# A change to a kernel

A Trainium2 kernel in raw Bass. Each change is traced through the code before it is run; then its result is given, and at the end why.

## The inputs

From the reference program:

~~~python
D_MODEL = 1024
BATCH = 1
SEQ = 512
DEPTH = 1
CHUNK = 64
Q_BLOCK = 128
CONV_DIM = D_MODEL // 2
CONV_WIDTH = 3
N_HEADS = 8
NOPE_DIM = 64
ROPE_DIM = 32
V_DIM = 64
Q_LORA = 384
KV_LORA = 256
ROPE_THETA = 10000.0
D_FF = 2816
PLE_DIM = 256
EPS = 1e-6
QK_DIM = NOPE_DIM + ROPE_DIM
SPLIT_SIZES = (CONV_DIM, CONV_DIM, CONV_DIM, Q_LORA, KV_LORA, ROPE_DIM, D_MODEL, D_MODEL)
N_IN = CONV_DIM * 3 + Q_LORA + KV_LORA + ROPE_DIM + 2 * D_MODEL
DEPTH_2 = 2
N_A_LAYERS = DEPTH_2 // 2
N_B_LAYERS = DEPTH_2 - N_A_LAYERS
MEM_LEN = 256
MEM_HEADS = 4
MEM_HEAD_DIM = 64
MEM_W = MEM_HEADS * MEM_HEAD_DIM
MIX_W = D_MODEL
MAIN_W = MIX_W - MEM_W
GLA_HEADS = 4
GLA_DV = MAIN_W // GLA_HEADS
GLA_DK = GLA_DV // 2
GLA_RANK = 16
GLA_GATE_NORM = 16.0
GLA_CHUNK = 16
NSA_HEADS = 12
NSA_GROUPS = 4
NSA_HEAD_DIM = MAIN_W // NSA_HEADS
NSA_REP = NSA_HEADS // NSA_GROUPS
CMP_BLOCK = 32
CMP_STRIDE = 16
CMP_HIDDEN = 128
SEL_BLOCK = 64
SEL_TOPK = 16
WINDOW = 512
Q_BLOCK_2 = 64
def setup_inputs(seed=0):
    out = dict(first_inputs(seed))
    for name, value in second_inputs(seed + 1).items():
        if name != "x":
            out[name + "_2"] = value
    return out
def setup_inputs(seed=0):
    import zlib
    import numpy as np
    out = dict(_drawn_inputs(seed))
    spreads = {}
    factors = {'g_q_lat': 8.0,
     'g_kv_lat': 7.558,
     'b_ffn_conv': 7.341,
     'mem_2': 2.972,
     'norm_mix_2': 8.0,
     'norm_mem_2': 8.0,
     'w_mem_kv_2': 2.954,
     'norm_ffn_2': 8.0,
     'conv_b_2': 8.0,
     'gla_w_gate_up_2': 4.158,
     'gla_b_gate_2': 37.217,
     'gla_out_norm_2': 8.0,
     'kv_norm_2': 24.841,
     'cmp_pos_2': 32.265,
     'cmp_b1_2': 176.815,
     'cmp_b2_2': 200.0,
     'rel_bias_2': 12.988,
     'final_norm_2': 22.89}
    for name, (base, spread) in spreads.items():
        noise = np.random.default_rng([zlib.crc32(name.encode()), seed]).standard_normal(out[name].shape)
        drawn = base * np.exp(spread * noise) if base else spread * noise
        out[name] = jnp.asarray(drawn.astype(out[name].dtype))
    for name, factor in factors.items():
        out[name] = (out[name] * factor).astype(out[name].dtype)
    return out
~~~

## The kernel

This version passes the check below. Parts that the changes do not touch are left out, as marked.

~~~python
from contextlib import ExitStack
import numpy as np
import concourse.bass as bass
from concourse import mybir
P = 128
S = 512
TT = S // P
D = 1024
KD = D // P
EPS = 1e-6
NEG = -1e30
CONV = 512
# ... lines 13 to 15 left out
QK = NOPE + ROPE
ROPE_THETA = 10000.0
F_DIM = 2816
KF_ = F_DIM // P
# ... lines 20 to 22 left out
GH, GDK, GDV, GR = 4, 96, 192, 16
NH, NG, NDH = 12, 4, 64
REP = NH // NG
CMP_B, CMP_S, CMP_H = 32, 16, 128
NCMP = (S - CMP_B) // CMP_S + 1
LP = CMP_B // 2
BUCKETS, MAX_DIST = 32, 128
RING = 4
# ... lines 31 to 33 left out
SW = (1 + 2 + 3 + 4) * P
T_LAG, V_LAG = 7, 8
WIDE = 3
TW = 640
# ... lines 38 to 43 left out
NSA_ORDER = [(REP * (2 * t + g) + r) for t in range(NG // 2) for r in range(REP) for g in range(2)]
def _pack(blocks):
    units, at = [], UNIT
# ... lines 47 to 53 left out
def _cols(w, first, n=P):
# ... lines 55 to 63 left out
def weight_units(a):
    u = []
    def tiles(w, firsts, n=P):
        u.extend(_pack([b for f in firsts for b in _cols(w, f, n)]))
# ... lines 68 to 81 left out
    at = 3 * CONV
# ... lines 83 to 108 left out
    for first in range(2 * nk, 2 * nk + 2 * nv, 256):
        u.extend(_pack(_moving(w, first, 256)))
# ... lines 111 to 113 left out
    nk = NG * NDH
    spread(starts(w, [j * nk + i * P for j in (0, 1, 2, 4) for i in range(2)]))
    for j in (3, 5):
        u.extend(_pack(_moving(w, j * nk, nk)))
    w = a["nsa_w_in_2"][0]
    nq = NH * NDH
    heads = [w[:, NDH * x:NDH * (x + 1)] for x in NSA_ORDER]
# ... lines 121 to 128 stand in the diff
    return np.stack(u)
def _column_layout():
    at, where = 0, {}
    for name, n in [("mix_pre", 8), ("q_lat", 3), ("kv_lat", 2), ("mix_post", 8), ("ffn_pre", 8),
# ... lines 133 to 135 left out
                    ("cb2", 1), ("pos0", LP), ("pos1", LP), ("w2_0", NDH), ("w2_1", NDH),
# ... lines 137 to 143 left out
def columns(a):
    out = np.zeros((P, N_COL), np.float32)
    def put(name, v, step=1, shift=0):
        m = np.asarray(v, np.float32).reshape(-1, P).T
        at = COL[name] + shift
        out[:, at:at + step * m.shape[1]:step] = m
# ... lines 150 to 158 left out
    for name, w, b in (("ffn0", a["conv_ffn_w"][0], a["b_ffn_conv"][0]),
                       ("ffn1", a["conv_w_2"][0], a["conv_b_2"][0]),
                       ("ffn2", a["conv_w_2"][1], a["conv_b_2"][1])):
        for half in range(2):
            part = slice(half * F_DIM, (half + 1) * F_DIM)
# ... lines 164 to 171 left out
        at = COL[f"pos{i}"]
        out[:, at:at + LP] = a["cmp_pos_2"][i].reshape(LP, P).T
        at = COL[f"w2_{i}"]
# ... lines 175 to 233 left out
U_LATENT = 34 + 3 + 2 + 4
U_MEMORY = U_LATENT + 4 + 8 + 4 + U_FFN_UP + U_FFN_DOWN + 2 + 8 + 4 + 11 + 12
U_BRANCH = U_MEMORY + 8 + U_FFN_UP + U_FFN_DOWN + 8 + 4 + 9 + 4
class Count:
    def __init__(self, eng):
        self.eng, self.n, self.loop = eng, {}, None
    def did(self, ins, sem, wait=True):
        ins.then_inc(sem, 1)
        self.n[sem] = self.n.get(sem, 0) + 1
        if wait:
            self.eng.wait_ge(sem, self.at(sem))
    def tell(self, sem):
        self.eng.sem_inc(sem, 1)
        self.n[sem] = self.n.get(sem, 0) + 1
    def at(self, sem):
        n = self.n.get(sem, 0)
        if self.loop is None:
            return n
        i, start, per = self.loop
        return i * per[sem] + n if sem in per else n
# ... lines 254 to 257 left out
        for sem, n in self.n.items():
# ... lines 259 to 262 left out
def build_program(nc, weights, x_t, p_t, mem_t, cols, rws, positions, rel, wgate, consts, chunk, buckets,
# ... lines 264 to 274 left out
    x_at = base[0]
    xhi = fix("xhi", [P, KD, S], F32R)
    xlo = fix("xlo", [P, KD, S], F32R)
# ... lines 278 to 280 left out
    rstd = fix("rstd", [P, S])
# ... lines 282 to 296 left out
    KB = 1024
    arena = -(-base[0] // KB) * KB
    def put(name, shape, at, dt=F32):
        assert arena + at + int(np.prod(shape[1:])) * 4 <= 229344, (name, arena, at)
        return nc.alloc_sbuf_tensor_at(name, shape, dt, offset=arena + at)
# ... lines 302 to 321 left out
    vr = nc.alloc_sbuf_tensor_at("vr", [P, TW], F32, offset=mkt_at)
    s_a = put("s_a", [P, 4, SW], 32 * KB)
    pt_a = put("pt_a", [P, 2, SW], 52 * KB)
# ... lines 325 to 356 left out
    toep = put("toep", [P, NH, S], 12 * KB)
    kn = [put("ks", [P, 2, S], 36 * KB), put("kw", [P, 2, S], 40 * KB)]
    vn = [put("vs", [P, TT, NG * NDH], 44 * KB), put("vw", [P, TT, NG * NDH], 48 * KB)]
    kc = put("kc", [P, 2, 32], 52 * KB)
    gt = put("gt", [P, TT, 3 * NH], 52 * KB + 1280)
    mq2 = put("mq2", [P, 2, S], 86 * KB + 512)
# ... lines 363 to 374 stand in the diff
    acc = ctx.enter_context(nc.psum_tensor("acc", [P, 4, S], F32))
    sc = ctx.enter_context(nc.psum_tensor("sc", [P, 2, S], F32))
    ptp = ctx.enter_context(nc.psum_tensor("ptp", [P, S], F32))
    pv = ctx.enter_context(nc.psum_tensor("pv", [P, S], F32))
# ... lines 379 to 381 left out
    distances = nc.dram_tensor("distances", [NH, P * TW], F32, kind="Internal").ap()
    ident, ones = const[:, 0:P], const[:, P:2 * P]
    def C(name, i=0, n=1, p=slice(None)):
        return col[p, COL[name] + i:COL[name] + i + n]
# ... lines 386 to 392 stand in the diff
             "in_chunk in_p ple_sig gl_raw gl_ln in_masks f_ready gates_raw o_raw oroot_ready "
             "gates_ready hid_raw act_step in_row in_mem0 in_mem1 z_done hi_ready kpe_ready q_copied e_copied fm_ready fh_ready").split()
    sem = {n: ctx.enter_context(nc.semaphore(n)) for n in names}
    loaded = [ctx.enter_context(nc.semaphore(f"w_loaded{j}")) for j in range(RING)]
# ... lines 397 to 399 left out
    def causal(heads, dest, **more):
        offs = [sum(range(i + 1)) * P for i in range(TT)]
        items = [[dict(q=[q(i)], k=k(slice(0, (i + 1) * P)), n=(i + 1) * P, bias=bias[:, S - (i + 1) * P:S],
                       off=offs[i]) for i in range(TT)] for q, k, bias, v in heads]
# ... lines 404 to 407 left out
    def latent_couples():
        for pair in range(HA // 2):
            heads = [(lambda i, hd=hd: qf[0:QK, hd, i * P:(i + 1) * P], lambda w, hd=hd: kf[0:QK, hd, w], chunkm,
# ... lines 411 to 423 left out
    def branch_couples():
        def half(e):
            return slice(e * NDH, (e + 1) * NDH)
        def small(pairs):
            n = len(pairs)
            items, turns = [], []
            for e in range(2):
# ... lines 431 to 434 left out
                first, last = 2 * pairs[0] + e, 2 * pairs[-1] + e + 1
# ... lines 436 to 440 left out
        for pair in range(NH // 2):
# ... lines 442 to 446 left out
            for b in range(2):
                heads = [(lambda i, e=e: qn[half(e), pair, i * P:(i + 1) * P],
                          lambda keys, e=e: kn[b][half(e), t, keys], toep[:, 2 * pair + e, :],
# ... lines 450 to 486 left out
        at = sum(len(x["src"]) for x in c["turns"][0][:k]) * P
        return at, at + len(c["turns"][0][k]["src"]) * P
    def readers(c, k):
        before, (a0, a1) = c["latest"], place(c, k)
# ... lines 491 to 495 left out
        before, x = c["held"], c["items"][e][j]
# ... lines 497 to 500 left out
    plan_a = Plan(latent_couples(), None)
    plan_1 = Plan(memory_couples(mq1, 0), plan_a)
    plan_2 = Plan(list(memory_couples(mq2, 1)) + list(branch_couples()), plan_1)
    block = ctx.enter_context(nc.Block(no_gpsimd_drain=False))
    @block.sync
    def _(sp):
# ... lines 507 to 512 left out
        for j in range(RAW, RING):
            sp.wait_ge(sem["w_split"], j - RAW + 1)
            load(j, j)
        with sp.Fori(1, N_UNITS // RING) as i:
            for j in range(RING):
                sp.wait_ge(sem["w_split"], i * RING + (j - RAW + 1))
                load(i * RING + j, j)
        for unit in range(N_UNITS // RING * RING, N_UNITS):
            sp.wait_ge(sem["w_split"], unit - RAW + 1)
# ... lines 522 to 527 left out
    def _(pool):
        def split(unit, j, turn, used):
            pool.wait_ge(loaded[j], turn)
            if used is not None:
                pool.wait_ge(sem["w_used"], used)
            pool.sem_inc(sem["w_open"], 1)
            nc.gpsimd.tensor_scalar(whi[:, j, :], wraw[:, j % RAW, :], 1.0, 1.0, ALU.mult, ALU.mult).then_inc(sem["w_hi"], 1)
            pool.wait_ge(sem["w_hi"], unit + 1)
            nc.gpsimd.tensor_tensor(wlo[:, j, :], wraw[:, j % RAW, :], plain(whi[:, j, :]),
                                    ALU.subtract).then_inc(sem["w_split"], 1)
# ... lines 538 to 548 left out
        def normalise(plan, s):
            for g in plan.steps():
# ... lines 551 to 553 left out
                pool.wait_ge(sem["r_ready"], (c["item"] + 2 * j) // 2 + 1)
                for e in range(2):
                    x = c["items"][e][j]
                    if c["kind"] == "small":
                        p_ = x["s"].rearrange("p (a b) -> p a b", b=32)
                        r = cst[:, e, 2, 0:TT * x["many"]].unsqueeze(2).to_broadcast([P, TT * x["many"], 32])
# ... lines 560 to 563 left out
                        ins = nc.gpsimd.tensor_scalar(p_, p_, r, c["gate"](j, e) if c["gate"] else 1.0, ALU.mult,
                                                      ALU.mult)
                    ins.then_inc(sem["pn_ready"], 1)
        splits(0, U_LATENT + RING - 1)
        normalise(plan_a, s_a)
# ... lines 569 to 574 stand in the diff
    @block.tensor
    def _(pe):
        t = 0
        un = 0
# ... lines 579 to 582 left out
        def bank(tile, n=S, p=P):
            return acc[0:p, tile % 4, 0:n]
# ... lines 585 to 597 left out
        def spread(x_hi, x_lo, arrivals=None, between=None):
# ... lines 599 to 603 left out
            for k in range(KD):
# ... lines 605 to 608 left out
                for m in range(WIDE):
                    piece = k * WIDE + m
                    if piece % 8 == 0:
                        pe.wait_ge(sem["w_split"], un + 1)
# ... lines 613 to 618 left out
        def stationary(x_hi, x_lo, kts, tiles, n=S, fresh=0, late=None, between=None):
            nonlocal t, un
            piece = 0
            for m in range(tiles):
                open_tile(t)
                for k in range(kts):
                    if piece % 8 == 0:
                        pe.wait_ge(sem["w_split"], un + 1)
                    if m == 0 and k < fresh and (late is None or k == 0 or k > late):
                        pe.wait_ge(sem["x_ready"], xs + (k if late is None else max(k, late)) + 1)
                    if between and m in between and k == kts // 4:
                        between[m]()
                    slot, c = un % RING, piece % 8 * P
                    three(bank(t, n), whi[:, slot, c:c + P], wlo[:, slot, c:c + P], x_hi[:, k, 0:n],
                          x_lo[:, k, 0:n], k == 0, k == kts - 1, piece % 8 == 0 and un > 0,
                          sem["acc_ready"] if k == kts - 1 else None)
                    piece += 1
                    if piece % 8 == 0 or (m == tiles - 1 and k == kts - 1):
                        piece = -(-piece // 8) * 8
                        un += 1
                t += 1
        def stationary_loop(x_hi, x_lo, turns, groups=4, kts=KD, fresh=None):
# ... lines 641 to 643 left out
            with pe.Fori(0, turns) as i:
                for m in range(groups):
                    open_tile(t + m, i * groups + (t + m - 3))
                    for k in range(kts):
                        unit = m * per + k // 8
                        if k % 8 == 0:
                            pe.wait_ge(sem["w_split"], i * (groups * per) + (un + unit + 1))
# ... lines 651 to 658 left out
        def moving(x_hi, x_lo, kts, n, tiles=TT):
# ... lines 660 to 665 left out
                    pe.wait_ge(sem["w_split"], un + 1)
# ... lines 667 to 681 left out
                    pe.wait_ge(sem["w_split"], un + k // 4 + 1)
# ... lines 683 to 699 left out
                pe.wait_ge(sem["o_free"], pairs_done)
            nc.tensor.matmul(pv[:, 0:cols_], ones, sqsum[:, 0:cols_], start=True, stop=True)\
                .then_inc(sem["bc_ready"], 1)
            bc += 1
        def sum_tokens(tiles=TT):
# ... lines 705 to 709 left out
            m.then_inc(sem["bc_ready"], 1)
            bc += 1
        def memory(layer, between):
# ... lines 713 to 716 left out
            for k in range(KD):
                pe.wait_ge(sem["x_ready"], xs + k + 1)
                if k % 2 == 0:
                    pe.wait_ge(sem["w_split"], un + 1)
# ... lines 721 to 723 left out
                first, last = k == 0, k == KD - 1
# ... lines 725 to 737 left out
        def attention(plan, s, pts, between=None):
# ... lines 739 to 743 left out
            def scores(g):
# ... lines 745 to 749 left out
                for e in range(2):
                    item = c["item"] + 2 * j + e
# ... lines 752 to 760 left out
                                m = nc.tensor.matmul(acc[:, (c["item"] + e) % 4, at:at + 32], x["q"][i][h], x["k"][h],
                                                     start=True, stop=True)
                                if h == x["many"] - 1 and i == TT - 1:
                                    m.then_inc(sem["sc_ready"], 1)
# ... lines 765 to 767 left out
                    nc.tensor.matmul(acc[:, (c["item"] + 2 * j + e) % 4, 0:x["n"]], x["q"][0], x["k"], start=True,
                                     stop=True).then_inc(sem["sc_ready"], 1)
            def turn(g):
# ... lines 771 to 773 left out
                for e in range(2):
                    items, x = c["items"][e], c["turns"][e][k]
                    pe.wait_ge(sem["pn_ready"], c["item"] + 2 * (len(items) - 1) + e + 1)
# ... lines 777 to 784 left out
                    for b, a in enumerate(x["src"]):
                        if c["kind"] == "small":
                            o, of = sc[0:x["width"], e, b * P:(b + 1) * P], a
                        else:
                            o, of = sc[:, e, b * P:(b + 1) * P], s[:, 2 * c["slot"] + e, a:a + P]
                        m = nc.tensor.transpose(o, of, ident)
                    m.then_inc(sem["t_ready"], 1)
            def values(g):
# ... lines 793 to 800 left out
                if c["opens"] and k == 0 and pairs_done >= 2:
                    pe.wait_ge(sem["o_free"], pairs_done - 1)
# ... lines 803 to 816 left out
                m.then_inc(sem["pv_done"], 1)
# ... lines 818 to 822 left out
            pe.wait_ge(sem["s_ready"], plan.n["item"])
            pe.wait_ge(sem["act_copied"], plan.n["act"])
            pe.wait_ge(sem["dve_copied"], plan.n["dve"])
        def feed_forward(squared):
# ... lines 827 to 833 left out
            stationary_loop(fhi, flo, KD // 4, kts=KF_,
                            fresh={k: xs + max(k, KF_ - 4) + 1 for k in (0, *range(KF_ - 3, KF_))})
            xs += KF_
            return up
        pe.wait_ge(sem["in_const"], 16)
        spread(xhi, xlo)
        xs += KD
        stationary(xhi, xlo, KD, 1, between={0: lambda: sum_features(KD)})
        stationary_loop(xhi, xlo, 2)
        pe.wait_ge(sem["in_rel"], 16)
        pe.wait_ge(sem["in_bk"], 16)
# ... lines 845 to 850 left out
        stationary(xhi, xlo, KD, 2, between={0: lambda: sum_features(3), 1: lambda: sum_features(2)})
# ... lines 852 to 854 left out
        stationary(lathi[:, 0:3, :], latlo[:, 0:3, :], 3, HA, fresh=3)
        xs += 3
        stationary(lathi[:, 3:5, :], latlo[:, 3:5, :], 2, 4, fresh=2)
        xs += 2
        moving(lathi[:, 3:5, :], latlo[:, 3:5, :], 2, HA * VD)
        stationary(yhi, ylo, KC_, KD)
        pe.wait_ge(sem["qkv_ready"], 2)
        assert un == U_LATENT
        attention(plan_a, s_a, pt_a)
        pe.wait_ge(sem["x_ready"], xs + HA // 2)
# ... lines 865 to 875 stand in the diff
        pe.wait_ge(sem["x_ready"], xs + 2)
        xs += 2
        stationary(p_hi, p_lo, 2, KD, between={1: lambda: sum_features(KD)})
        mark["ple"] = t
        spread(xhi, xlo)
        xs += KD
        stationary(xhi, xlo, KD, 5)
        memory(1, lambda: sum_features(KD))
        spread(xhi, xlo)
        xs += KD
        stationary(xhi, xlo, KD, 1, between={0: lambda: sum_features(KD)})
# ... lines 887 to 897 left out
        for lv in range(1, N_SUMS + 1):
# ... lines 899 to 917 left out
            for hd in range(GH):
                if e_done >= 4:
                    pe.wait_ge(sem["e_free"], e_done - 3)
                if e_done < 4:
                    pe.wait_ge(sem["o_free"], pairs_done)
# ... lines 923 to 974 left out
        spread(xhi, xlo, between={5: lambda: sum_features(KD)})
        xs += KD
        stationary(xhi, xlo, KD, 1)
        sum_tokens()
        stationary(xhi, xlo, KD, 4)
        moving(xhi, xlo, KD, NG * NDH)
        moving(xhi, xlo, KD, NG * NDH)
        pe.wait_ge(sem["x_ready"], xs + 2)
        xs += 2
        spread(xhi, xlo)
        xs += KD
# ... lines 986 to 992 stand in the diff
            m = nc.tensor.transpose(acc[:, t % 4, i * 3 * NH:(i + 1) * 3 * NH],
                                    tmp[0:3 * NH, i * P:(i + 1) * P], ident[0:3 * NH, 0:3 * NH])
        m.then_inc(sem["acc_ready"], 1)
        t += 1
        pe.wait_ge(sem["hid_ready"], 1)
        open_tile(t)
        nc.tensor.matmul(bank(t, NG * NCMP, NDH), C("w2_0", 0, NDH), hid[:, 0, 0:NG * NCMP], start=True,
                         stop=True).then_inc(sem["acc_ready"], 1)
        t += 1
        pe.wait_ge(sem["hid_ready"], 2)
        open_tile(t)
        for g in range(NG):
            m = nc.tensor.matmul(acc[0:NCMP, t % 4, g * NDH:(g + 1) * NDH], hid[:, 1, g * NCMP:(g + 1) * NCMP],
# ... lines 1006 to 1014 stand in the diff
        feed_forward(True)
        sum_features(KD)
        assert un == N_UNITS, un
    @block.vector
    def _(dve):
# ... lines 1020 to 1024 left out
        V = nc.vector
# ... lines 1026 to 1033 left out
        def did(ins):
            n.did(ins, sem["dve_step"])
        def split(hi, lo, src, gain=None):
            if gain is None:
                did(V.tensor_copy(hi, src))
                n.did(V.tensor_tensor(lo, src, plain(hi), ALU.subtract), sem["x_ready"])
            else:
                did(V.tensor_scalar(hi, src, gain, None, ALU.mult))
                n.did(V.scalar_tensor_tensor(lo, src, gain, plain(hi), ALU.mult, ALU.subtract),
                      sem["x_ready"])
        def add_square(first, cols_=S):
# ... lines 1045 to 1059 left out
        def stage(gain, before=None, squares=True, late=False):
# ... lines 1061 to 1070 left out
        def stage_after(y, post, gain, squares=True, meanwhile=None):
            nonlocal his
            for k in range(KD + 1):
                part = (tmp, rstd2)[k % 2][:, :]
                if k < KD:
                    n.did(V.scalar_tensor_tensor(part, y[:, k, :], C(post, k), rstd[:, :], ALU.mult, ALU.mult),
                          sem["dve_step"], False)
# ... lines 1078 to 1085 left out
                if k < KD:
                    dve.wait_ge(sem["dve_step"], n.at(sem["dve_step"]))
                    n.did(V.tensor_tensor(h[:, k, :], h[:, k, :], part, ALU.add), sem["src_ready"], False)
# ... lines 1089 to 1095 left out
        def residual(k):
            ins = V.tensor_tensor(h[:, k, :], h[:, k, :], take(), ALU.add)
            give(ins)
            n.tell(sem["src_ready"])
        def gather_down(y):
            for k in range(KD):
                give(V.tensor_copy(y[:, k, :], take()))
                n.tell(sem["src_ready"])
# ... lines 1104 to 1106 left out
        def feed_forward(which):
            factor(rstd[:, :])
            did(V.memset(u[:, :, 0:2], 0.0))
            per = {sem["acc_free"]: 4, sem["u_ready"]: 4, sem["dve_step"]: 4, sem["c_ready"]: 4,
# ... lines 1111 to 1113 left out
            with dve.Fori(0, KF_ // 2) as i:
# ... lines 1115 to 1119 left out
                for pair in range(2):
                    for half in range(2):
                        src = take()
                        give(V.tensor_tensor(u[:, half, 2:], src, rstd[:, :], ALU.mult))
                        n.tell(sem["u_ready"])
                    if pair:
                        low(0)
                    for half in range(2):
# ... lines 1128 to 1131 left out
                        did(V.scalar_tensor_tensor(c, u[:, half, 1:S + 1], w[1], c, ALU.mult, ALU.add))
                        n.did(V.scalar_tensor_tensor(c, u[:, half, 0:S], w[0], c, ALU.mult, ALU.add),
# ... lines 1134 to 1137 left out
            n.leave(KF_ // 2)
            t_add(4 * (KF_ // 2 - 1))
            ffn_seen[0] += KF_ // 2
        ffn_seen = [0]
# ... lines 1142 to 1148 stand in the diff
                    return
                if c["kind"] == "small":
                    return scored_small(c)
                for e in range(2):
                    x, item = c["items"][e][j], c["item"] + 2 * j + e
                    dve.wait_ge(sem["sc_ready"], item + 1)
                    if turned_of(c, j, e):
                        dve.wait_ge(sem["t_ready"], turned_of(c, j, e))
                    n.did(V.tensor_tensor_reduce(s[:, 2 * c["slot"] + e, x["off"]:x["off"] + x["n"]],
# ... lines 1158 to 1173 stand in the diff
            def inverted(g):
                c, j = plan.round(g)
                if c is None:
                    return
                dve.wait_ge(sem["p_ready"], c["item"] + 2 * j + 2)
                if c["kind"] == "rows":
                    n.did(V.reciprocal(stat[:, c["slot"], 2, 2 * j:2 * j + 2], stat[:, c["slot"], 1, 2 * j:2 * j + 2]),
                          sem["r_ready"], False)
# ... lines 1182 to 1187 left out
                for e in range(2):
                    r = cst[:, e, 2, 0:many].rearrange("p (t h) -> p t h", t=TT)
                    ins = V.tensor_tensor(r, r, gt[:, :, c["items"][e][0]["heads"]], ALU.mult)
                    n.did(ins, sem["r_ready" if e else "dve_step"], not e)
            def copied(g):
# ... lines 1193 to 1196 left out
                dve.wait_ge(sem["t_ready"], c["turn"] + 2 * k + 2)
                if c["kind"] == "small":
                    to, of = x["to"][0:x["width"], :], sc[0:x["width"], 1, :]
                else:
                    c0, c1 = place(c, k)
                    if readers(c, k):
                        dve.wait_ge(sem["pv_done"], readers(c, k))
                    to, of = pts[:, 1, c0:c1], sc[:, 1, 0:c1 - c0]
                n.did(V.tensor_copy(to, of), sem["dve_copied"], False)
            def output(g):
# ... lines 1207 to 1209 left out
                dve.wait_ge(sem["pv_done"], c["pv"] + k + 1)
                hi, lo, tile = c["dest"]
                of = pvs[c["pair"] % 2]
# ... lines 1213 to 1215 left out
                n.tell(sem["o_free"])
# ... lines 1217 to 1255 left out
            dve.wait_ge(sem["yh_ready"], i + 1)
# ... lines 1257 to 1261 left out
            n.tell(sem["prod_ready"])
# ... lines 1263 to 1265 left out
            dve.wait_ge(sem["tap_ready"], i + 1)
            did(V.scalar_tensor_tensor(c, prod[:, 1:S + 1], C("conv_a", 3 * i + 1), c, ALU.mult, ALU.add))
            did(V.scalar_tensor_tensor(c, prod[:, 0:S], C("conv_a", 3 * i), c, ALU.mult, ALU.add))
            n.did(V.tensor_tensor(c, c, tmp[:, :], ALU.mult), sem["y_ready"])
# ... lines 1270 to 1274 left out
        n.tell(sem["vr_ready"])
# ... lines 1276 to 1294 left out
        for first, count, gain, root in ((0, 3, "q_lat", rstd2), (3, 2, "kv_lat", rstd3)):
# ... lines 1296 to 1308 left out
            n.did(V.tensor_tensor(qf[rot, i, :], a[rot, :], cs[rot, :], ALU.mult), sem["dve_step"], False)
# ... lines 1310 to 1315 left out
            n.did(V.tensor_scalar(kf[0:NOPE, 2 * i, :], a[0:NOPE, :], -QK ** -0.5, None, ALU.mult), sem["dve_step"], False)
# ... lines 1317 to 1320 left out
        n.tell(sem["qkv_ready"])
# ... lines 1322 to 1326 left out
        t0 = t
        def mixed_low(i):
            dve.wait_ge(sem["mh_ready"], i + 1)
# ... lines 1330 to 1336 left out
            n.did(V.tensor_tensor(a, a, sg[:, i, :], ALU.add), sem["mix_ready"])
# ... lines 1338 to 1340 left out
        dve.wait_ge(sem["dist_out"], 16)
# ... lines 1342 to 1389 left out
        def take_half():
            nonlocal halves
            to = vg if halves < 6 else gg
# ... lines 1393 to 1397 left out
        for lv in range(1, N_SUMS + 1):
# ... lines 1399 to 1416 left out
            for hd in range(GH):
                dve.wait_ge(sem["f_ready"], GH * (lv - 1) + hd + 1)
                if lv <= LEVELS:
                    half = 2 ** (lv - 1)
                    def part(x, late):
                        v = x[0:GDK, hd, :].rearrange("p (n b) -> p n b", b=2 * half)
                        return v[:, :, half:2 * half] if late else v[:, :, 0:half]
                    n.did(V.tensor_tensor(part(fb, True), part(fb, True), part(qg, True), ALU.mult),
                          sem["dve_step"], False)
                    n.did(V.tensor_tensor(part(fb, False), part(fb, False), part(kg, False), ALU.mult),
                          sem["g_ready"], False)
                elif lv == LEVELS + 1:
                    n.did(V.tensor_copy(decay[0:GDK, TT * hd:TT * hd + TT], fb[0:GDK, hd, P - 1:S:P]),
                          sem["dve_step"], False)
# ... lines 1431 to 1437 left out
        n.tell(sem["gates_raw"])
        for i in range(TT):
            give(V.tensor_copy(kout[:, i, :], take(P, GH * GDK)))
            n.tell(sem["kout_ready"])
        def og_norm(i):
# ... lines 1443 to 1445 left out
            for hd in range(GH):
                vcols = slice(hd * GDV, (hd + 1) * GDV)
                n.did(V.scalar_tensor_tensor(o_g[:, i, vcols], o_g[:, i, vcols], ro[:, hd:hd + 1],
                                             gg[:, i, vcols], ALU.mult, ALU.mult),
                      sem["og_ready" if hd == GH - 1 else "dve_step"], False)
        for i in range(TT):
            for hd in range(GH):
                vcols = slice(hd * GDV, (hd + 1) * GDV)
                give(V.tensor_copy(o_g[:, i, vcols], take(P, GDV)))
                n.tell(sem["o_raw"])
                if i < TT - 1:
# ... lines 1457 to 1462 left out
                    n.tell(sem["st_ready"])
# ... lines 1464 to 1467 left out
            for to in ([0, 1], [2], [3], [])[i]:
                gates = gg[:, to, :].rearrange("p (h d) -> p h d", d=GDV)
                n.did(V.tensor_tensor(gates, gates, row[:, ROW["onorm"]:ROW["onorm"] + GDV].unsqueeze(1)
                                      .to_broadcast([P, GH, GDV]), ALU.mult), sem["dve_step"], False)
        def og_out(i):
            nonlocal his
            for first, last in ((0, 4), (4, 6)):
                a = take(P, (last - first) * P).rearrange("p (c n) -> p c n", n=P)
                to = slice(i * P, (i + 1) * P)
# ... lines 1477 to 1480 left out
                n.tell(sem["x_ready"])
# ... lines 1482 to 1486 left out
        softmaxes(plan_1, s_1, pt_1)
        for k in range(KD):
            residual(k)
            if k:
                add_square(k == 1)
        stage("nffn1", squares=False, late=True)
# ... lines 1493 to 1525 stand in the diff
            give(V.scalar_tensor_tensor(qn[:, i, :], take(), -NDH ** -0.5, rstd[:, :], ALU.mult, ALU.mult))
# ... lines 1527 to 1539 stand in the diff
            rr = slice(g % 2 * NDH, g % 2 * NDH + NDH)
            ins = V.tensor_scalar(kc[rr, g // 2, 0:NCMP], a[:, g * NCMP:(g + 1) * NCMP],
                                  C("cb2", p=slice(0, NDH)), None, ALU.add)
            if g < NG - 1:
                did(ins)
            else:
                give(ins)
        n.tell(sem["kc_ready"])
        did(V.memset(vcw[:, :, :].rearrange("p a b -> p (a b)"), 0.0))
        a = take(NCMP, NG * NDH).rearrange("p (g d) -> p g d", d=NDH)
        for pair in range(NH // 2):
            at, g = pair % 4 * 32, pair // REP * 2
            ins = V.tensor_tensor(vcw[at:at + NCMP, 2 * pair:2 * pair + 2, :], a[:, g:g + 2, :],
                                  row[0:NCMP, ROW["cb2r"]:ROW["cb2r"] + NDH].unsqueeze(1)
                                  .to_broadcast([NCMP, 2, NDH]), ALU.add)
            if pair < NH // 2 - 1:
# ... lines 1556 to 1566 stand in the diff
                add_square(k == 1)
        stage("nffn2", squares=False, late=True)
        feed_forward("ffn2")
        for k in range(KD):
            residual(k)
# ... lines 1572 to 1574 left out
        factor(rstd[:, :])
# ... lines 1576 to 1579 left out
    def _(act):
# ... lines 1581 to 1585 left out
        A = nc.scalar
        def load(to, what, name):
            act.dma_start(to, what).then_inc(sem[name], 16)
        def did(ins):
            n.did(ins, sem["act_step"])
        def warm(func):
            did(A.activation(spare[:, :], C("eps"), func))
        def square(what):
# ... lines 1594 to 1596 left out
            n.did(A.activation(sq[:, sqs % 2, 0:what.shape[-1]], what, ACT.Square), sem["sq_ready"])
# ... lines 1598 to 1610 left out
        def squares(tiles, arrived=None):
# ... lines 1612 to 1619 left out
        def root(to, count):
            nonlocal bc
            warm(ACT.Sqrt)
            act.wait_ge(sem["bc_ready"], bc + 1)
# ... lines 1624 to 1647 left out
        def softmaxes(plan, s, pts, between=None):
            def raised(g):
                c, j = plan.round(g)
                if c is None:
                    return
                for e in range(2):
                    x, item = c["items"][e][j], c["item"] + 2 * j + e
                    act.wait_ge(sem["s_ready"], item + 1)
                    if c["kind"] == "small":
                        ins = A.activation(x["s"], x["s"], ACT.Exp, scale=-1.0)
                    else:
                        p_ = s[:, 2 * c["slot"] + e, x["off"]:x["off"] + x["n"]]
                        st_ = stat[:, c["slot"], :, 2 * j + e:2 * j + e + 1]
                        ins = A.activation(p_, p_, ACT.Exp, scale=-1.0, bias=st_[:, 0, :], accum_out=st_[:, 1, :])
                    n.did(ins, sem["p_ready"], False)
            def copied(g):
                c, k = plan.turn(g)
                if c is None:
                    return
                for e in range(2):
                    if c["copy"][k, e][0] != "act":
                        continue
                    x = c["turns"][e][k]
                    act.wait_ge(sem["t_ready"], c["turn"] + 2 * k + e + 1)
                    if c["kind"] == "small":
                        to, of = x["to"][0:x["width"], :], sc[0:x["width"], e, :]
                    else:
                        c0, c1 = place(c, k)
                        if readers(c, k):
                            act.wait_ge(sem["pv_done"], readers(c, k))
                        to, of = pts[:, e, c0:c1], sc[:, e, 0:c1 - c0]
                    n.did(A.activation(to, of, ACT.Copy), sem["act_copied"], False)
            warm(ACT.Exp)
            for g in plan.steps():
                if between and g in between:
                    between[g]()
                copied(g - T_LAG)
                raised(g - 1)
        def tiles(x, count=KD):
            return [x[:, k, :] for k in range(count)]
# ... lines 1688 to 1695 left out
        squares(tiles(h), lambda k: act.wait_ge(in_x[k // 2], 16))
        root(rstd[:, :], D)
        for i in range(KC_):
            act.wait_ge(sem["prod_ready"], i + 1)
            n.did(A.activation(conv[i % 2], prod[:, 2:], ACT.Identity, scale=C("conv_a", 3 * i + 2)), sem["tap_ready"])
            act.wait_ge(sem["y_ready"], i + 1)
            n.did(A.activation(yhi[:, i, :], conv[i % 2], ACT.Copy), sem["yh_ready"])
            if i == 1:
                act.wait_ge(sem["angle_ready"], 1)
                n.did(A.activation(cs[NOPE:P, :], ang[NOPE:P, 0, :], ACT.Sin), sem["sine_ready"])
# ... lines 1706 to 1710 left out
        for i in range(2 * KD):
            act.wait_ge(sem["gate_in"], i + 1)
            n.did(A.activation(sg[:, i, :], sg[:, i, :], ACT.Sigmoid), sem["sig_ready"])
        act.wait_ge(sem["kpe_ready"], 1)
        for i in range(HA):
            did(A.activation(kf[NOPE:QK, i, :], kpe[NOPE:QK, :], ACT.Copy, scale=-QK ** -0.5))
        for i in range(HA):
            tile = mark["q"] + i
            act.wait_ge(sem["acc_ready"], tile + 1)
            n.did(A.activation(qf[0:NOPE, i, :], acc[0:NOPE, tile % 4, :], ACT.Copy), sem["q_copied"], False)
        for i in range(4):
            tile = mark["q"] + HA + i
            act.wait_ge(sem["acc_ready"], tile + 1)
            n.did(A.activation(kf[0:NOPE, 2 * i + 1, P:], acc[NOPE:P, tile % 4, P:], ACT.Copy, scale=-QK ** -0.5),
# ... lines 1725 to 1734 stand in the diff
            act.wait_ge(sem["mix_ready"], i + 1)
            n.did(A.activation(xhi[:, i, :], acc[:, (mark["mix"] + i) % 4, :], ACT.Copy), sem["mh_ready"])
        squares(tiles(mem[0][0]), lambda k: act.wait_ge(sem["in_mem0"], 16))
        root(rstd_m[:, :], D)
        root(rstd_mt[:, :], D)
        squares(tiles(y_o))
        root(rstd[:, :], D)
        highs("ffn_pre")
        root(rstd[:, :], D)
# ... lines 1744 to 1753 left out
        for k in range(KD):
# ... lines 1755 to 1758 left out
            n.did(A.activation(e[:, k, :], acc[:, tile % 4, :], ACT.Copy), sem["e_copied"], False)
        highs(None, False)
        warm(ACT.Sigmoid)
        for k in range(KD + 1):
            if k < KD:
# ... lines 1764 to 1767 left out
                n.did(A.activation(gs[:, k % 2, :], acc[:, tile % 4, :], ACT.Sigmoid), sem["ple_sig"])
# ... lines 1769 to 1775 left out
        flat = "p a b -> p (a b)"
# ... lines 1777 to 1780 left out
        for lv in range(1, N_SUMS + 1):
            for hd in range(GH):
                act.wait_ge(sem["e_ready"], GH * (lv - 1) + hd + 1)
                if lv >= 3:
                    act.wait_ge(sem["acc_ready"], mark["pairs", lv - 2])
                n.did(A.activation(f[lv % 2][0:GDK, hd, :], ebank[hd][0:GDK, :], ACT.Exp), sem["f_ready"])
                n.tell(sem["e_free"])
# ... lines 1788 to 1790 left out
        for i in range(TT):
# ... lines 1792 to 1795 left out
            part = slice(GH * i, GH * (i + 1))
            n.did(A.activation(oroot[:, part], osum[:, part], ACT.Sqrt, scale=1.0 / GDV, bias=C("eps")),
                  sem["oroot_ready"])
        for i in range(TT):
            for first, last in ((0, 4), (4, 6)):
                tile = mark["og"] + 2 * i + first // 4
                act.wait_ge(sem["acc_ready"], tile + 1)
                n.did(A.activation(xhi[:, first:last, i * P:(i + 1) * P],
                                   acc[:, tile % 4, 0:(last - first) * P].rearrange("p (c n) -> p c n", n=P),
                                   ACT.Copy), sem["hi_ready"], False)
# ... lines 1806 to 1812 left out
        act.wait_ge(sem["z_done"], 1)
        act.wait_ge(sem["dist_out"], 16)
        width = TW - 1
        for t in range(NG // 2):
            for g in range(2):
                first = REP * (2 * t + g)
                act.dma_start(toep[:, 2 * REP * t + g:2 * REP * (t + 1):2, :],
                              distances[first:first + REP, P - 1:P - 1 + P * width]
                              .rearrange("h (p n) -> p h n", n=width)[:, :, 0:S]).then_inc(sem["in_toep"], 16)
        nw = NG * NCMP
        for j in range(2):
            act.wait_ge(sem["hid_raw"], j + 1)
            n.did(A.activation(hid[:, j, 0:nw], hid[:, j, 0:nw], ACT.Silu), sem["hid_ready"])
# ... lines 1826 to 1840 stand in the diff
        squares(tiles(h))
        root(rstd[:, :], D)
    ctx.close()
def feature_major(x):
# ... lines 1845 to 1875 left out
~~~

## The check

Each version is built for the chip and then run in the instruction-level simulator with its race detector on. The run must end, and the outputs must be finite and agree with the reference within bounds. A version can fail by a data race, a semaphore race, a deadlock, NaN or inf, wrong values, a read of memory that it has not written, or a refusal by the build. The simulator fills memory that was never written with NaN and refuses most reads of bytes that still belong to an earlier tile.

## Change 1, to the kernel above

~~~diff
--- before.py
+++ after.py
@@ -121,8 +121,8 @@
     spread(starts(np.concatenate(heads, 1), range(0, nq, P)))
     for j in range(2):
         tiles(a["cmp_w1_2"][j], [0])
+    tiles(w[:, [nq + 3 * x + b for b in range(3) for x in NSA_ORDER]], [0], 3 * NH)
     tiles(w, [nq + 3 * NH + i * P for i in range(2)])
-    tiles(w[:, [nq + 3 * x + b for b in range(3) for x in NSA_ORDER]], [0], 3 * NH)
     w = a["w_out_2"][1]
     tiles(np.concatenate([w[NDH * x:NDH * (x + 1)] for x in NSA_ORDER] + [w[NH * NDH:]]), range(0, D, P))
     ffn(a["w_up_2"][1], a["w_down_2"][1])
@@ -363,12 +363,11 @@
     s_2 = put("s_2", [P, 4, SW], 54 * KB)
     pt_2 = put("pt_2", [P, 2, SW], 74 * KB)
     cst = put("cst", [P, 2, 3, 16], 86 * KB)
-    cbias = nc.alloc_sbuf_tensor_at("cbias", [P, TT, NH, 32], F32, offset=x_at + 6 * KB)
     s_c = nc.alloc_sbuf_tensor_at("s_c", [P, 3, S], F32, offset=x_at + 22 * KB)
     vcw = nc.alloc_sbuf_tensor_at("vcw", [P, NH, NDH], F32, offset=u_at)
     pt_c = [sq[:, 0, :], sq[:, 1, :], sqsum[:, :], put("pt_c", [P, S], 84 * KB)[:, :]]
-    z = put("z", [P, NG, S], 12 * KB)
-    zw = put("zw", [P, LP, NG * NCMP], 20 * KB)
+    z = [put(f"z{j}", [P, NG, S], (12 + 8 * j) * KB) for j in range(2)]
+    zw = put("zw", [P, LP, NG * NCMP], 28 * KB)
     zhi = [put(f"zhi{j}", [P, LP, NG * NCMP], at * KB, F32R) for j, at in enumerate((62, 78))]
     zlo = [put(f"zlo{j}", [P, LP, NG * NCMP], at * KB, F32R) for j, at in enumerate((70, 54))]
     hid = sq
@@ -386,7 +385,7 @@
     def plain(ap):
         return ap.bitcast(F32)
     names = ("w_open w_split out_ready out_done w_used w_hi acc_free x_ready acc_ready ss_added rs_ready e_free "
-             "o_free bc_ready sc_ready pn_ready act_copied dve_copied t_ready pv_done r_ready cb_clear cb_ready kc_ready valid_in prod_ready tap_ready y_ready yh_ready mix_ready mh_ready in_rel in_bk in_const "
+             "o_free bc_ready sc_ready pn_ready act_copied dve_copied t_ready pv_done r_ready x_dead sc_clear kc_ready valid_in prod_ready tap_ready y_ready yh_ready mix_ready mh_ready in_rel in_bk in_const "
              "qkv_ready lr_ready in_wg in_sums la_ready e_ready g_ready kout_ready st_ready og_ready "
              "hid_ready gln_ready in_toep dve_step sq_ready src_ready u_ready c_ready a_ready v_ready "
              "s_ready p_ready vr_ready in_col in_pos angle_ready sine_ready dist_out gate_in sig_ready "
@@ -569,6 +568,8 @@
         splits(U_LATENT + RING - 1, U_MEMORY + RING - 1)
         normalise(plan_1, s_1)
         splits(U_MEMORY + RING - 1, U_BRANCH + RING - 1)
+        pool.wait_ge(sem["x_dead"], 1)
+        nc.gpsimd.memset(s_c[:, :, :].rearrange("p a b -> p (a b)"), -NEG).then_inc(sem["sc_clear"], 1)
         pool.wait_ge(sem["valid_in"], 1)
         normalise(plan_2, s_2)
         splits(U_BRANCH + RING - 1, N_UNITS)
@@ -865,11 +866,11 @@
         xs += HA // 2
         mark["mix"] = t
         stationary(yhi, ylo, KC_, KD)
-        stationary(xhi, xlo, KD, 3, fresh=KD)
+        stationary(xhi, xlo, KD, 4, fresh=KD)
         xs += KD
         sum_features(KD, MEM)
         sum_tokens(MEM // P)
-        stationary(xhi, xlo, KD, KD - 3)
+        stationary(xhi, xlo, KD, KD - 4)
         memory(0, lambda: sum_features(KD))
         mark["up0"] = feed_forward(False)
         mark["down0"] = t
@@ -986,7 +987,7 @@
         stationary(xhi, xlo, KD, 3)
         for j in range(2):
             stationary(zhi[j], zlo[j], LP, 1, n=NG * NCMP)
-        stationary(xhi, xlo, KD, 3)
+        stationary(xhi, xlo, KD, 2)
         pe.wait_ge(sem["gln_ready"], 1)
         open_tile(t)
         for i in range(TT):
@@ -1006,9 +1007,11 @@
                                  C("w2_1", 0, NDH), start=True, stop=True)
         m.then_inc(sem["acc_ready"], 1)
         t += 1
+        stationary(xhi, xlo, KD, 1)
         assert un == U_BRANCH
         pe.wait_ge(sem["qkv_ready"], 3)
-        attention(plan_2, s_2, pt_2, {2 * TT: lambda: pe.wait_ge(sem["kc_ready"], 1)})
+        attention(plan_2, s_2, pt_2, {TT: lambda: pe.wait_ge(sem["qkv_ready"], 4),
+                                      2 * TT: lambda: pe.wait_ge(sem["kc_ready"], 1)})
         xs += (NH + MH) // 2
         pe.wait_ge(sem["x_ready"], xs)
         stationary_loop(xhi, xlo, 2)
@@ -1142,7 +1145,7 @@
         def t_add(k):
             nonlocal t
             t += k
-        def softmaxes(plan, s, pts, before_small=None):
+        def softmaxes(plan, s, pts):
             def scored(g):
                 c, j = plan.round(g)
                 if c is None:
@@ -1158,16 +1161,22 @@
                                                  acc[:, item % 4, 0:x["n"]], x["bias"], 1.0, 3e38, ALU.add, ALU.min,
                                                  stat[:, c["slot"], 0, 2 * j + e:2 * j + e + 1]), sem["s_ready"], False)
             def scored_small(c):
-                if before_small and c["pairs"][0] == 0:
-                    before_small()
+                dve.wait_ge(sem["in_toep"], 16 * NG)
+                dve.wait_ge(sem["sc_clear"], 1)
                 for e in range(2):
                     x, item = c["items"][e][0], c["item"] + e
                     many, low = TT * x["many"], cst[:, e, 0, 0:TT * x["many"]]
                     dve.wait_ge(sem["sc_ready"], item + 1)
                     p_ = x["s"].rearrange("p (a b) -> p a b", b=32)
-                    did(V.tensor_tensor(x["s"].rearrange("p (t h b) -> p t h b", t=TT, b=32),
-                                        acc[:, item % 4, 0:x["n"]].rearrange("p (t h b) -> p t h b", t=TT, b=32),
-                                        cbias[:, :, x["heads"], :], ALU.add))
+                    to = x["s"].rearrange("p (t h b) -> p t h b", t=TT, b=32)
+                    of = acc[:, item % 4, 0:x["n"]].rearrange("p (t h b) -> p t h b", t=TT, b=32)
+                    for i in range(TT):
+                        keys = min(NCMP, 7 + 8 * i)
+                        first = S - P + CMP_B - 1 - P * i
+                        n.did(V.tensor_tensor(to[:, i, :, 0:keys], of[:, i, :, 0:keys],
+                                              toep[:, x["heads"], first:first + CMP_S * (keys - 1) + 1:CMP_S], ALU.add),
+                              sem["dve_step"], False)
+                    dve.wait_ge(sem["dve_step"], n.at(sem["dve_step"]))
                     did(V.tensor_reduce(low, p_, AX, ALU.min))
                     n.did(V.tensor_tensor(p_, p_, low.unsqueeze(2).to_broadcast([P, many, 32]), ALU.subtract),
                           sem["s_ready"], False)
@@ -1493,33 +1502,35 @@
         feed_forward("ffn1")
         stage("nkv", residual)
         factor(rstd[:, :])
+        def windows(j):
+            for part in range(2):
+                l0, t0 = part * LP // 2, part * CMP_S
+                win = z[j][:, :, t0:t0 + CMP_S * NCMP].rearrange("p g (c l) -> p l g c", l=CMP_S)[:, 0:CMP_S:2]
+                did(V.tensor_tensor(zw[:, l0:l0 + LP // 2, :].rearrange("p l (g c) -> p l g c", g=NG), win,
+                                    C(f"pos{j}", l0, LP // 2).unsqueeze(2).unsqueeze(3)
+                                    .to_broadcast([P, LP // 2, NG, NCMP]), ALU.add))
+            flat = "p a b -> p (a b)"
+            split(zhi[j][:, :, :].rearrange(flat), zlo[j][:, :, :].rearrange(flat), zw[:, :, :].rearrange(flat))
         for j in range(2):
             for k in range(2):
                 a = take()
                 for g in range(2):
                     rr = slice(g * NDH, (g + 1) * NDH)
-                    did(V.tensor_tensor(z[0:NDH, 2 * k + g, :], a[rr, :], rstd[rr, :], ALU.mult))
-                    ins = V.tensor_tensor(z[NDH:P, 2 * k + g, 0:S - 1], a[rr, 1:], rstd[rr, 1:], ALU.mult)
+                    did(V.tensor_tensor(z[j][0:NDH, 2 * k + g, :], a[rr, :], rstd[rr, :], ALU.mult))
+                    ins = V.tensor_tensor(z[j][NDH:P, 2 * k + g, 0:S - 1], a[rr, 1:], rstd[rr, 1:], ALU.mult)
                     if g == 0:
                         did(ins)
                     else:
                         give(ins)
-            for part in range(2):
-                l0, t0 = part * LP // 2, part * CMP_S
-                win = z[:, :, t0:t0 + CMP_S * NCMP].rearrange("p g (c l) -> p l g c", l=CMP_S)[:, 0:CMP_S:2]
-                did(V.tensor_tensor(zw[:, l0:l0 + LP // 2, :].rearrange("p l (g c) -> p l g c", g=NG), win,
-                                    C(f"pos{j}", l0, LP // 2).unsqueeze(2).unsqueeze(3)
-                                    .to_broadcast([P, LP // 2, NG, NCMP]), ALU.add))
-            flat = "p a b -> p (a b)"
-            split(zhi[j][:, :, :].rearrange(flat), zlo[j][:, :, :].rearrange(flat), zw[:, :, :].rearrange(flat))
-        n.tell(sem["z_done"])
         for j in range(2):
             for k in range(2):
                 give(V.tensor_tensor(kn[j][:, k, :], take(), rstd[:, :], ALU.mult))
         factor(rstd_t[:, :])
         for j in range(2):
+            windows(j)
             for i in range(TT):
                 give(V.tensor_scalar(vn[j][:, i, :], take(P, NG * NDH), rstd_t[:, i:i + 1], None, ALU.mult))
+        n.tell(sem["z_done"])
         nw = NG * NCMP
         stage("nmix1", squares=False)
         for i in range(6):
@@ -1527,13 +1538,14 @@
         for j in range(2):
             give(V.tensor_scalar(hid[:, j, 0:nw], take(P, nw), C("cb1", j), None, ALU.add))
             n.tell(sem["hid_raw"])
-        for i in range(2):
+        def memory_query(i):
             give(V.scalar_tensor_tensor(mq2[:, i, :], take(), -MDH ** -0.5, rstd[:, :], ALU.mult, ALU.mult))
+            n.tell(sem["qkv_ready"])
         give(V.tensor_tensor(tmp[0:3 * NH, :], take(3 * NH), rstd[0:3 * NH, :], ALU.mult))
         n.tell(sem["gln_ready"])
+        memory_query(0)
         give(V.tensor_copy(gt[:, :, :].rearrange("p a b -> p (a b)"), take(P, TT * 3 * NH)))
         n.tell(sem["gates_raw"])
-        n.tell(sem["qkv_ready"])
         did(V.memset(kc[:, :, :], 0.0))
         a = take(NDH, nw)
         for g in range(NG):
@@ -1556,11 +1568,11 @@
                 did(ins)
             else:
                 give(ins)
-        did(V.memset(cbias[:, :, :, :].rearrange("p a b c -> p (a b c)"), -NEG))
-        n.tell(sem["cb_clear"])
+        memory_query(1)
+        n.tell(sem["x_dead"])
         dve.wait_ge(sem["gates_ready"], 2)
         n.did(V.tensor_scalar(gt[:, 0, 0:NH], gt[:, 0, 0:NH], C("valid"), None, ALU.mult), sem["valid_in"])
-        softmaxes(plan_2, s_2, pt_2, lambda: dve.wait_ge(sem["cb_ready"], 1))
+        softmaxes(plan_2, s_2, pt_2)
         for k in range(KD):
             residual(k)
             if k:
@@ -1725,10 +1737,12 @@
                   sem["q_copied"], False)
         act.wait_ge(sem["q_copied"], HA + 4)
         n.tell(sem["qkv_ready"])
-        act.wait_ge(sem["vr_ready"], 1)
-        act.dma_start(distances.rearrange("h (r n) -> h r n", n=TW),
-                      vr[0:NH, :].unsqueeze(1).to_broadcast([NH, P, TW])).then_inc(sem["dist_out"], 16)
-        softmaxes(plan_a, s_a, pt_a)
+        def write_distances():
+            act.wait_ge(sem["vr_ready"], 1)
+            act.wait_ge(sem["w_split"], U_LATENT + RING - 1)
+            act.dma_start(distances.rearrange("h (r n) -> h r n", n=TW),
+                          vr[0:NH, :].unsqueeze(1).to_broadcast([NH, P, TW])).then_inc(sem["dist_out"], 16)
+        softmaxes(plan_a, s_a, pt_a, {TT: write_distances})
         act.wait_ge(sem["pv_done"], plan_a.n["pv"])
         load(mem[0][0][:, :, :], mem_t, "in_mem0")
         for i in range(KD):
@@ -1826,15 +1840,7 @@
         act.wait_ge(sem["gates_raw"], 2)
         n.did(A.activation(gt[:, :, :].rearrange(flat), gt[:, :, :].rearrange(flat), ACT.Sigmoid),
               sem["gates_ready"])
-        def short_bias():
-            act.wait_ge(sem["cb_clear"], 1)
-            act.wait_ge(sem["in_toep"], 16 * NG)
-            for i in range(TT):
-                keys = min(NCMP, 7 + 8 * i)
-                first = S - P + CMP_B - 1 - P * i
-                ins = A.activation(cbias[:, i, :, 0:keys], toep[:, :, first:first + CMP_S * (keys - 1) + 1:CMP_S], ACT.Copy)
-                n.did(ins, sem["cb_ready" if i == TT - 1 else "act_step"])
-        softmaxes(plan_2, s_2, pt_2, {TT + 2: short_bias})
+        softmaxes(plan_2, s_2, pt_2)
         squares(tiles(h))
         root(rstd[:, :], D)
         feed_forward("ffn2", ACT.Silu)
~~~

### Trace

1. Hunks in order.
- Weights: the 36-column gate tile moves ahead of the two memory-query tiles.
- Allocations: `cbias` is removed. `z` becomes two 8 KB buffers at 12 and 20 KB, and `zw` moves from 20 to 28 KB.
- Semaphores: `x_dead` and `sc_clear` replace `cb_clear` and `cb_ready`.
- Pool: a memset of `s_c` after `x_dead`.
- PE: a 3/5 split of eight tiles becomes 4/4. Gate plus first memory query come before the transposes, the second query after the `w2` products. `qkv_ready` 3 and 4 replace a single 3.
- DVE: small scores add `toep` directly. Window building moves after the K tiles. `z_done` and the query evacuations move.
- ACT: the distance DMA moves into `plan_a`'s softmax, and `short_bias` is gone.

2. Weight order against PE and DVE. Each of the three tiles has 8 blocks, one unit. PE now runs `stationary(..., 2)`, which consumes the gate and query 0. It then runs the gate transpose, the two `w2` products and `stationary(..., 1)` for query 1. DVE takes gate (`tmp`), `memory_query(0)`, `gt`, `kc`, `vcw`, `memory_query(1)`. The orders match tile for tile, and `un` still totals `U_BRANCH`.

3. Does the late query deadlock the ring? Pool first runs splits up to unit `U_BRANCH+2`. That unit's slot last held `U_BRANCH-2`, so it needs `w_used` at `U_BRANCH-1`, which PE raises on starting unit `U_BRANCH-1`. That unit is split earlier and needs nothing from the later memset. Only afterwards does Pool wait for `x_dead`. No cycle.

4. Is the memset safe? `s_c` is 3·512·4 = 6 KB at `x_at+22 KB`. `xhi` takes 0–16 KB and `xlo` 16–32 KB, so it covers `xlo[3..5]`. The last PE reader before attention is query 1. `x_dead` follows `take()` in `memory_query(1)`, which waits for that tile's last matmul. The Trainium skill's TensorE page states that matmuls start and complete in program order, so the earlier readers are finished too. The DVE writes of `xlo` were waited for through `x_ready`. The operand is F32 SBUF, legal on GpSimd.

5. Does the padding survive until the second small couple? `vcw` uses `pair % 4`, suggesting groups of 4 and 2 pairs. Per `e` they need 512 and 256 columns: 2·512 + 2·256 = 1536, exactly `s_c`. With the first group in rows 0 and 1, the second lies in row 2, on `xlo[5]`. Pair outputs 0 to 3 reach at most `xlo[3]`, which is row 0. Memory outputs belong at tiles 6 and 7. The assignment itself is left out, but the sizes leave no reuse of a padded region.

6. Are the direct adds equal to the old bias? For i = 0: keys 7, first 415, last index 511. For i = 1: keys 15, first 287, last 511. For i = 3: keys 31, first 31, last 511. Shapes are [P, many, keys] on all three operands, using the same `x["heads"]` slice. One input is PSUM, the other SBUF. Formerly the unfilled keys held score + 1e30, which is 1e30 in fp32; now they hold the memset's 1e30. The minimum and exponent are unchanged.

7. Ordering of those adds. `in_toep` is 16·4 = 64, met by four DMAs, two by two, and the wait is for the whole total. `sc_clear` orders the memset. Four `dve_step` increments precede the explicit wait, so `tensor_reduce` sees all four. Later row couples read `toep` after this same DVE wait, so removing `cb_ready` leaves no gap there.

8. The z rearrangement. `z[0]` is 12–20 KB, `z[1]` 20–28, and `zw` is 16·124·4 = 7936 B from 28 KB, ending before `ks` at 36 KB. All sit inside `toep`'s 12–36 KB. The toep DMA waits `z_done`, now told after `windows(1)`, whose final split is waited. Could 28–36 KB still be live when `windows(0)` writes it? That comes after the K takes, later in DVE than the old `z_done`, at which the old kernel already released the DMA onto these bytes; by then ffn1's residual products had been taken. The ACT and DVE stages of ffn1 fed those products. Highest column read in a window is 16 + 480 + 14 = 510; the upper half is written to 510. No unwritten byte.

9. Could the delayed windows stall PE? PE runs z tiles, K tiles and both `moving` calls before waiting `x_ready` at `xs + 2`. DVE's `windows(0)` needs only z, and `windows(1)` follows the first V evacuation. Both splits arrive by that wait, before `stage("nmix1")`. ACT's roots must precede its `z_done` wait, since nothing printed between the toep DMA and the hid activations is a root. No cycle appears.

10. Query readiness and banks. `memory_query(0)` tells count 3 and `memory_query(1)` count 4. A memory couple has TT = 4 rounds, so the second starts at g = 4, where PE waits 4. At attention's start the gate, `kc`, `vcw` and query 1 tiles may all be unread, filling four banks. Do scores overwrite them? Formerly `kc` and `vcw` could be unread in two banks while the first four items use all four banks, and neither `qkv_ready` 3 nor the printed waits covered those. The guarding lines of `scores` or `attention` are left out. If they count freed tiles through `t`, the extra tiles are covered; a guard tuned to two banks would not be. This stays open.

11. The 4/4 split. Four outputs fit four banks. The fourth opens when the last mix tile is freed, and `fresh=KD` already requires all mixed splits. DVE's memory statistics therefore need no early drain, and a fifth tile still waits until after both sums. It closes, subject to the sums using banks outside `acc`: `sum_features` uses `pv`, while the body of `sum_tokens` is left out.

12. The distance DMA. At step 4 ACT waits `vr_ready`, told by DVE before its softmaxes, and `w_split ≥ U_LATENT+3`. Pool reaches that before `normalise(plan_a)`, with `w_used` at `U_LATENT-1`, raised before PE enters attention. It depends on no later ACT work. The later `dist_out` waits in DVE and ACT still precede reuse of `vr` and the toep reads.

13. No failure is established. The riskiest access is the memset over `xlo[3..5]`, closed by `n.tell(sem["x_dead"])` after the last query's take. The residual doubt is the unseen bank guard at attention's start, which would show as a data race. The forecast is a pass.

Verdict before the run: it passes the check (chance of passing: 81 in 100).

### Result

The version passed the check. It also gave the right result on a Trainium2 chip.

## Why change 1 passed

A near version deadlocked:

~~~text
DeadlockException: Deadlock detected!
simulate(): machine quiescent with 8 timeline(s) still parked — deadlock:
  Core 0: PE waits for DVE, DVE waits for ACT, ACT waits for PE.
  The program has branches, so an instruction said to be still to come may never run.
  Core 0: PE is stuck at I-2065 (EventSemaphore, just before kernel.py:592): acc_free (Sem106) is 68 and must be >= 69. DVE I-8866 (TensorCopy, kernel.py:1105) would add 1, but comes 4 instructions after I-8860, where DVE is stuck; 224 more instructions would add to it.
[cut]
~~~

From that version to this one:

~~~diff
--- before.py
+++ after.py
@@ -867,9 +867,9 @@
         mark["mix"] = t
         stationary(yhi, ylo, KC_, KD)
-        stationary(xhi, xlo, KD, 6, fresh=KD)
+        stationary(xhi, xlo, KD, 4, fresh=KD)
         xs += KD
         sum_features(KD, MEM)
         sum_tokens(MEM // P)
-        stationary(xhi, xlo, KD, KD - 6)
+        stationary(xhi, xlo, KD, KD - 4)
         memory(0, lambda: sum_features(KD))
         mark["up0"] = feed_forward(False)
~~~

It holds most narrowly at `stationary(xhi, xlo, KD, 4, fresh=KD)`, before `sum_features(KD, MEM)` and `sum_tokens(MEM // P)`. The rule comes from the code: `acc` has four banks, `acc[0:p, tile % 4, 0:n]`, and the printed loop form of `open_tile` asks for `t + m - 3` frees. Tiles placed ahead of the sums must fit without a drain that depends on those sums.

Four fit: the fourth reuses the last mix tile's bank, whose drain DVE makes while splitting the mixed output. A fifth needs the first new tile drained.

The near version had 6. Its PE stuck at `acc_free` 68, needing 69. With one free per tile, that is tile 72 waiting for tile 68, the fifth after eight mix tiles. The `TensorCopy` I-8866 that would free it comes 4 instructions after I-8860, where DVE waits for ACT. ACT likely waits in `root(rstd_m[:, :], D)` on `bc_ready`, which the sums raise, and PE issues those only after all six tiles. The message gives the cycle PE, DVE, ACT but not the ACT instruction, so that pair is likely. With `KD - 4` the fifth tile follows the sums.

The trace in hindsight. The forecast was right. Step 11 decided it: "Four outputs fit four banks" and "a fifth tile still waits until after both sums". Recounting gives the same: the fourth new tile takes the bank of the eighth mix tile, and the fifth that of the first new one. The near run supports it.

Step 10's open doubt about four unread banks at attention's start did not fail in this run; its guard stays unprinted. Step 11's proviso on the body of `sum_tokens` likewise met no failure. Steps 5 and 9 also lean on unprinted lines: the small-couple assignment and where ACT's roots stand. Step 13 called the memset riskiest, while the near run shows that the 4/4 split has no spare bank.

To carry over. When moving matmul tiles ahead of a reduction whose result the evacuating engine waits for before it frees them, count those tiles against the accumulator banks that earlier, independent drains free. With four banks here, four tiles may precede the sums; the near version's six deadlocked at the fifth.
